# A change to a kernel

A Trainium2 kernel in raw Bass. Each change is traced through the code before it is run; then its result is given, and at the end why.

## The inputs

From the reference program:

~~~python
D_MODEL = 1024
BATCH = 1
SEQ = 256
DEPTH = 1
DEC_BATCH = 1
DEC_SEQ = 256
PAST_LEN = 128
PLE_DIM = 256
EPS = 1e-6
CONV_K = 4
SSD_HEADS = 16
SSD_HEAD_DIM = 64
SSD_INNER = SSD_HEADS * SSD_HEAD_DIM
SSD_GROUPS = 4
SSD_STATE = 128
SSD_XBC = SSD_INNER + 2 * SSD_GROUPS * SSD_STATE
SSD_CHUNK = 128
GDN_HEADS = 8
GDN_HEAD_DIM = 128
GDN_INNER = GDN_HEADS * GDN_HEAD_DIM
GDN_CHUNK = 64
PEER_HEADS = 8
PEER_KEYS = 128
PEER_EXPERTS = PEER_KEYS * PEER_KEYS
PEER_QDIM = 256
PEER_TOPK = 16
PEER_BLOCK = 128
IN_SIZES = (SSD_INNER, SSD_XBC, 2 * SSD_HEADS, 3 * GDN_INNER, GDN_INNER, 2 * GDN_HEADS, 2 * GDN_HEADS, D_MODEL, D_MODEL)
IN_COLS = sum(IN_SIZES)
IN_SPLITS = tuple(int(s) for s in np.cumsum(IN_SIZES)[:-1])
kernel_name = 'hybrid_bissd_bigdn_peer_encoder'
~~~

The reference program's inputs, by name, type and shape:

~~~text
x_prompt: float32 [1, 256, 1024]
x_sample: float32 [1, 256, 1024]
p_prompt: float32 [1, 1, 256, 256]
p_sample: float32 [1, 1, 256, 256]
norm_mix: float32 [1, 1024]
w_in: float32 [1, 1024, 9280]
ssd_conv_w: float32 [1, 4, 2048]
ssd_conv_b: float32 [1, 2048]
ssd_a_log: float32 [1, 2, 16]
ssd_dt_bias: float32 [1, 2, 16]
ssd_d: float32 [1, 16]
ssd_norm: float32 [1, 1024]
w_ssd_out: float32 [1, 1024, 1024]
gdn_conv_w: float32 [1, 4, 3072]
gdn_a_log: float32 [1, 2, 8]
gdn_dt_bias: float32 [1, 2, 8]
gdn_norm: float32 [1, 128]
w_gdn_out: float32 [1, 1024, 1024]
w_out: float32 [1, 1024, 1024]
norm_ffn: float32 [1, 1024]
peer_query: float32 [1, 1024, 2048]
peer_keys: float32 [1, 8, 2, 128, 128]
expert_u: float32 [1, 16384, 1024]
expert_v: float32 [1, 16384, 1024]
norm_ple: float32 [1, 1024]
w_ple_gate: float32 [1, 1024, 1024]
w_ple_proj: float32 [1, 256, 1024]
norm_final: float32 [1024]
~~~

## The kernel

This version passes the check below. Parts that the changes do not touch are left out, as marked.

~~~python
import collections
import numpy as np
import concourse.bass as bass
from concourse import mybir
from concourse.alu_op_type import AluOpType as ALU
ACT = mybir.ActivationFunctionType
AX = mybir.AxisListType
F32 = mybir.dt.float32
F32R = mybir.dt.float32r
U32 = mybir.dt.uint32
P = 128
SEQS = 2
L = 256
T = SEQS * L
TT = T // P
# ... lines 16 to 29 left out
DENSE = 3
TD = DENSE * P
PICK = T // P - DENSE
# ... lines 33 to 74 left out
    def take(self, name, shape, dt=F32):
        size = 4 * int(np.prod(shape[1:]))
        size += -size % 32
        assert self.at + size <= self.end, (name, self.at + size - self.end)
        t = self.nc.alloc_sbuf_tensor_at(f"{name}_sb", shape, dt, offset=self.at)
        self.at += size
        return t
def bits32(x):
    return x.bitcast(F32)
# ... lines 84 to 86 left out
AT_XT, AT_OG, AT_CH, AT_WORK, AT_END = 57.25, 73.25, 89.25, 169.25, 222.5
# ... lines 88 to 93 left out
def build(nc, ins, outs):
# ... lines 95 to 100 left out
    def region(start, end):
        return Region(nc, base + int(start * KB), base + int(end * KB))
    m.sem, m.region = sem, region
    m.held = {e.engine: nc.alloc_semaphore(name=n) for e, n in ((nc.scalar, "act_passed_a_wait"), (nc.gpsimd, "pool_passed_a_wait"), (nc.vector, "dve_passed_a_wait"))}
    r = region(0, AT_XT)
# ... lines 106 to 113 left out
    m.nh = r.take("n_high", [P, KT, T], F32R)
    m.nl = r.take("n_low", [P, KT, T], F32R)
# ... lines 116 to 118 left out
    m.ps = nc.alloc_psum_tensor("ps", [P, 8, CW], F32)
    m.gate_pre = nc.dram_tensor("gate_pre", (SIDE, P, T), F32, kind="Internal").ap()
# ... lines 121 to 142 left out
class NormT:
    def __init__(self, nc, m, region, tag, col):
        self.nc, self.m, self.col = nc, m, col
        self.xs = region.take(f"{tag}_scaled", [P, TT, D])
# ... lines 147 to 149 left out
    def act(self, act, ready=lambda tt: None, between=lambda: None):
        m = self.m
        for tt in range(TT):
            ready(tt)
            act.activation(self.xs[:, tt, :], m.h[:, tt, :], ACT.Square,
# ... lines 155 to 158 left out
        for kt in range(KT):
            act.wait_ge(self.turned, kt + 1)
            act.activation(m.nh[:, kt, :], m.ps[:, kt, :], ACT.Copy,
                           scale=m.colp[:, self.col + kt:self.col + kt + 1]).then_inc(self.high_done, 1)
    def dve(self, dve):
# ... lines 164 to 171 left out
        for kt in range(KT):
            dve.wait_ge(self.high_done, kt + 1)
            dve.scalar_tensor_tensor(m.nl[:, kt, :], m.ps[:, kt, :], m.colp[:, self.col + kt:self.col + kt + 1],
                                     bits32(m.nh[:, kt, :]), ALU.mult, ALU.subtract).then_inc(self.out_done, 1)
    def pe(self, pe):
        m = self.m
        for tt in range(TT):
            pe.wait_ge(self.scaled, tt + 1)
            for kt in range(KT):
                last = pe.transpose(m.ps[:, kt, tt * P:(tt + 1) * P], self.xs[:, tt, kt * P:(kt + 1) * P], sq(m, "eye"))
                if tt == TT - 1:
                    last.then_inc(self.turned, 1)
class NormTiles(NormT):
    def act(self, act, ready=lambda tt: None, between=lambda: None):
        m = self.m
        def squares(tt):
            ready(tt)
            act.activation(self.xs[:, tt, :], m.h[:, tt, :], ACT.Square,
                           accum_out=m.stat[:, 0, tt:tt + 1]).then_inc(self.sq_done, 1)
        def root(tt):
            act.wait_ge(self.ms_done, tt + 1)
            act.activation(m.stat[:, 2, tt:tt + 1], m.stat[:, 1, tt:tt + 1], ACT.Sqrt).then_inc(self.root_done, 1)
        squares(0)
        for tt in range(1, TT):
            squares(tt)
            root(tt - 1)
        root(TT - 1)
        between()
        for kt in range(KT):
            act.wait_ge(self.turned, kt + 1)
            act.activation(m.nh[:, kt, :], m.ps[:, kt, :], ACT.Copy,
                           scale=m.colp[:, self.col + kt:self.col + kt + 1]).then_inc(self.high_done, 1)
    def dve(self, dve, ready=lambda: None):
        m, st = self.m, Steps(dve, self.vec)
        def mean(tt):
            dve.wait_ge(self.sq_done, tt + 1)
            dve.tensor_scalar(m.stat[:, 1, tt:tt + 1], m.stat[:, 0, tt:tt + 1], 1.0 / D, EPS, ALU.mult, ALU.add).then_inc(self.ms_done, 1)
        def scale(tt):
            dve.wait_ge(self.root_done, tt + 1)
            st.done(dve.reciprocal(m.stat[:, 0, tt:tt + 1], m.stat[:, 2, tt:tt + 1]))
            dve.tensor_scalar(self.xs[:, tt, :], m.h[:, tt, :], m.stat[:, 0, tt:tt + 1], None,
                              ALU.mult).then_inc(self.scaled, 1)
        mean(0)
        for tt in range(1, TT):
            mean(tt)
            scale(tt - 1)
        scale(TT - 1)
        ready()
        for kt in range(KT):
            dve.wait_ge(self.high_done, kt + 1)
            dve.scalar_tensor_tensor(m.nl[:, kt, :], m.ps[:, kt, :], m.colp[:, self.col + kt:self.col + kt + 1],
                                     bits32(m.nh[:, kt, :]), ALU.mult, ALU.subtract).then_inc(self.out_done, 1)
def mixer_stages(nc, m):
    m.xt = m.region(AT_XT, AT_OG).take("ssd_tokens", [P, TT, D])
    at = lambda tile, name, dt: m.region(AT_CH + 2 * tile, AT_CH + 2 * tile + 8).take(f"first_{name}", [P, KT // 2, CW], dt)
    m.first_w, m.first_low, m.first_high = at(CH_K, "weights", F32), at(CH_K, "low", F32R), at(CH_Q, "high", F32R)
    m.og = m.region(AT_OG, AT_CH).take("gdn_tokens", [P, TT, D])
    m.ch = m.region(AT_CH, AT_WORK).take("channels", [P, N_CONV, T])
    r = m.region(AT_END - 4.25, AT_END)
    m.small = r.take("small", [P, TT, 64])
    m.decay = r.take("decay", [P, TT, 48])
    m.edk = r.take("gdn_decays", [P, 4, TT, 16])
    m.ned = r.take("gdn_neg_decay", [P, 2, TT, 16])
    for stage in (project_stage, ssd_stage, gdn_stage):
        stage(nc, m)
        end_stage(nc, m)
def log1p_coeffs():
    return [1.0 / (2 * n + 1) for n in range(0, 10)]
CH_X, CH_K, CH_V, CH_Q, CH_B, CH_C = 0, 8, 16, 24, 32, 36
def project_stage(nc, m):
    m.vt = m.ch[:, CH_X:CH_X + 8, :].rearrange("p (t a) n -> p t (a n)", t=TT)
    m.kt = m.ch[:, CH_V:CH_V + 8, :].rearrange("p (t a) n -> p t (a n)", t=TT)
    norm = NormTiles(nc, m, m.region(AT_CH, AT_WORK), "mix_norm", COL_MIX)
    x_in = [m.sem(f"tokens{tt}_loaded") for tt in range(TT)]
# ... lines 246 to 252 stand in the diff
    FIRST = (CH_K, CH_Q)
    NORMS_AT = [c + NH + LAG for c in FIRST]
    SPREAD_AT = [t + 3 for t in NORMS_AT]
    DECAYS_AT = NORMS_AT[0] + 1
    small_r, w_r, split_r = m.region(AT_XT, AT_OG), m.region(AT_OG, AT_CH), m.region(AT_WORK, AT_END - 4.25)
    w = w_r.take("w_slots", [P, 2, KT, CC])
    tmp = small_r.take("small_tmp", [P, 5, TT, 48])
    ws = small_r.take("w_small", [P, KT, 64])
    wsh, wsl = small_r.take("w_small_high", [P, KT, 64], F32R), small_r.take("w_small_low", [P, KT, 64], F32R)
# ... lines 262 to 268 stand in the diff
    norms_h, norms_l = (split_r.take(f"norms_{x}", [P, T], F32R) for x in ("high", "low"))
    strip = split_r.take("column_strip", [P, NH - 1 + P + 25], F32R)
    rows = split_r.take("row_selectors", [P, NH, P], F32R)
    w_in = [m.sem(f"w_slot{j}_loaded") for j in range(2)]
    part_in = [m.sem(f"w_first{h}_loaded") for h in range(2)]
    part_high, part_low = m.sem("w_first_high_done"), m.sem("w_first_low_done")
    ws_in, small_high, small_low = m.sem("w_small_loaded"), m.sem("w_small_high"), m.sem("w_small_low")
    high, low = m.sem("w_high_done"), m.sem("w_low_done")
    prod, taps0, conv, active = m.sem("channels_product"), m.sem("centre_tap"), m.sem("other_taps"), m.sem("channels_active")
    dve_s, gate_steps, act_small, dve_small = (m.sem(x) for x in ("conv_dve_steps", "small_dve_steps", "small_act", "small_dve"))
    exped, gate_out = m.sem("small_exps"), m.sem("gdn_decay_products")
    small_prod, small_out = m.sem("small_product"), m.sem("small_copied")
    small_staged, small_turned = m.sem("small_staged"), m.sem("small_turned")
    squared, summed, rooted, inverted, spread, scaled = (
        m.sem(x) for x in ("qk_squared", "qk_summed", "qk_rooted", "qk_inverted", "qk_spread", "qk_scaled"))
    split_h, split_l = m.sem("norms_high_done"), m.sem("norms_low_done")
    squared_h, squared_l = m.sem("qk_squares_high"), m.sem("qk_squares_low")
    made, zeroed = m.sem("selectors_made"), m.sem("strip_zeroed")
    turned, copied = m.sem("turned"), [m.sem(f"turned_copied_{x}") for x in ("act", "dve")]
    par = m.colp[:, COL_CONV:COL_MIX].rearrange("p (c k) -> p c k", k=5)
    HALF = KT // 2
    def laid(t):
        return t if t < CH_K else t + 16 if t < CH_V else t + 16 if t < CH_Q else t - 8 if t < CH_B else t - 24
    def tap(t, k):
        return par[:, laid(t), k:k + 1]
    def weights_of(c):
        return m.ins["w_conv"][laid(2 * c) // 2].rearrange("p (k n) -> p k n", n=CC)
    def turns_behind(t):
        for n, first in enumerate((CH_X + 6, CH_V + 6, CH_V + 14)):
            if first <= t < first + 8:
                return [8 * n + t - first]
        return []
    def turn(g):
        n, r = divmod(g, 8)
        half, tt = divmod(r, TT)
        return (CH_X, CH_V, CH_K)[n], (m.xt, m.vt, m.kt)[n], half, tt
    def head_of(t):
        for n, c in enumerate(FIRST):
            if c <= t < c + NH:
                return n * NH + t - c
        return None
    def spreads_behind(t):
        if SPREAD_AT[0] <= t < SPREAD_AT[0] + NH:
            return [t - SPREAD_AT[0]]
        k = 2 * (t - SPREAD_AT[1])
        return [NH + n for n in (k, k + 1) if 0 <= n < NH] if t < N_CONV else [NH + n for n in range(max(k, 0), NH)]
    def spread_bank(n):
        return 5 if n < NH else 4 + n % 2
    with nc.Block() as block:
        @block.sync
        def _(sp):
            def tokens(tt):
                x = m.ins["x_prompt"] if tt < TS else m.ins["x_sample"]
                sp.dma_start(m.h[:, tt, :], x[0, (tt % TS) * P:(tt % TS + 1) * P, :]).then_inc(x_in[tt], 16)
            def load(c):
                sp.dma_start(w[:, c % 2, :, :], weights_of(c)).then_inc(w_in[c % 2], 16)
            sq_src = m.ins["squares"].rearrange("p (n c) -> p n c", c=P)
            tokens(0)
            tokens(1)
            sp.dma_start(m.sq[:, 0, :], sq_src[:, 0, :]).then_inc(eye_in, 16)
            sp.dma_start(m.colp[:, :], m.ins["column_params"]).then_inc(col_in, 16)
            tokens(2)
            tokens(3)
            for h in range(2):
                ks = slice(h * HALF, (h + 1) * HALF)
                sp.dma_start(w[:, 0, ks, :], weights_of(0)[:, ks, :]).then_inc(part_in[h], 16)
            sp.dma_start(ws[:, :, :], m.ins["w_small"].rearrange("p (k n) -> p k n", n=64)).then_inc(ws_in, 16)
            load(1)
            sp.dma_start(m.rowp[:, :], m.ins["row_params"].broadcast_to([P, ROWS])).then_inc(const_in, 16)
            sp.dma_start(m.sq[:, 1:len(SQUARES), :], sq_src[:, 1:len(SQUARES), :]).then_inc(const_in, 16)
            sp.wait_ge(part_low, 2)
            load(2)
            for c in range(3, CHUNKS):
                sp.wait_ge(low, c - 2)
                load(c)
        @block.gpsimd
        def _(pool):
            pool.memset(m.eps[:, :], EPS)
            pool.memset(bits32(strip[:, :]), 0.0).then_inc(zeroed, 1)
            pool.wait_ge(zeroed, 1)
            pool.memset(bits32(strip[:, NH - 1:NH]), 1.0).then_inc(made, 1)
            for h in range(2):
                ks = slice(h * HALF, (h + 1) * HALF)
                pool.wait_ge(part_high, h + 1)
                pool.tensor_tensor(wl[:, 0, ks, :], w[:, 0, ks, :], bits32(wh[:, 0, ks, :]), ALU.subtract).then_inc(part_low, 1)
            pool.wait_ge(small_high, 1)
            pool.tensor_tensor(wsl[:, :, :], ws[:, :, :], bits32(wsh[:, :, :]), ALU.subtract).then_inc(small_low, 1)
            for c in range(1, CHUNKS):
                pool.wait_ge(high, c)
                pool.tensor_tensor(wl[:, c % 2, :, :], w[:, c % 2, :, :], bits32(wh[:, c % 2, :, :]), ALU.subtract).then_inc(low, 1)
# ... lines 359 to 362 left out
        def _(pe):
            def tile_product(t, ready=lambda k: None):
# ... lines 365 to 368 left out
                if t >= BANKS:
                    pe.wait_ge(conv, t - BANKS + 1)
                products(pe, m.ps[:, t % BANKS, :], [(wh[:, j, k, f], wl[:, j, k, f]) for k in range(KT)],
# ... lines 372 to 374 left out
                if k % HALF == 0:
                    pe.wait_ge(part_low, k // HALF + 1)
            def spreads(t):
                for n in spreads_behind(t):
                    if n == 0:
                        pe.wait_ge(made, 2)
                        pe.wait_ge(act_small, 1)
                    if n % NH == 0:
                        pe.wait_ge(split_l, n // NH + 1)
                    if n >= 1:
                        pe.wait_ge(scaled, n if n <= NH else n - 1)
                    for last, part in enumerate((norms_h, norms_l)):
                        ins = pe.matmul(m.ps[:, spread_bank(n), :], rows[:, n % NH, :], part[:, :], start=last == 0, stop=last == 1)
                    ins.then_inc(spread, 1)
            pe.wait_ge(eye_in, 16)
            norm.pe(pe)
            for t in range(N_CONV):
                tile_product(t, first if t == 0 else lambda k: None)
                if t == 1:
                    pe.wait_ge(small_low, 1)
                    products(pe, m.ps[0:64, 6, :], [(wsh[:, k, :], wsl[:, k, :]) for k in range(KT)],
                             [(m.nh[:, k, :], m.nl[:, k, :]) for k in range(KT)]).then_inc(small_prod, 1)
                if t == 2:
                    pe.wait_ge(small_staged, 1)
                    for tt in range(TT):
                        last = pe.transpose(m.ps[:, 7, tt * 64:(tt + 1) * 64], small_t[:, tt * P:(tt + 1) * P], sq(m, "eye")[0:64, 0:64])
                    last.then_inc(small_turned, 1)
                k = head_of(t - LAG)
                if k is not None:
                    if k == 0:
                        pe.wait_ge(made, 1)
                    if k == NH:
                        pe.wait_ge(rooted, 1)
                    pe.wait_ge(squared_l, k + 1)
                    j = k % NH
                    column = strip[:, NH - 1 - j:NH - 1 - j + P]
                    pe.matmul(m.ps[:, 4, :], column, s2_high[:, k % SQUARED, :], start=j == 0, stop=False)
                    pe.matmul(m.ps[:, 4, :], column, s2_low[:, k % SQUARED, :], start=False, stop=j == NH - 1).then_inc(summed, 1)
                if t == DECAYS_AT:
                    pe.wait_ge(const_in, 32)
                    pe.wait_ge(dve_small, 1)
                    g = m.decay[:, :, 32:48]
                    for n, mask in enumerate(("le", "ge", "gt", "lt")):
                        last = pe.matmul(m.ps[:, 5, n * 64:(n + 1) * 64], sq(m, mask), g, start=True, stop=True)
                    last.then_inc(gate_out, 1)
                spreads(t)
                for g in turns_behind(t):
                    base, _, half, tt = turn(g)
                    if base == CH_K:
                        pe.wait_ge(scaled, 4 * half + 4)
                    else:
                        pe.wait_ge(active, base + 4 * half + 4)
                    if g >= 2:
                        pe.wait_ge(copied[g % 2], g // 2)
                    for a in range(4):
                        last = pe.transpose(m.ps[:, 6 + g % 2, a * P:(a + 1) * P],
                                            m.ch[:, base + half * 4 + a, tt * P:(tt + 1) * P], sq(m, "eye"))
                    last.then_inc(turned, 1)
            spreads(N_CONV)
        @block.scalar
        def _(act):
            def split(c):
                act.wait_ge(w_in[c % 2], 16 * (c // 2 + c % 2))
                act.activation(wh[:, c % 2, :, :], w[:, c % 2, :, :], ACT.Copy).then_inc(high, 1)
            def first_weights():
                for h in range(2):
                    ks = slice(h * HALF, (h + 1) * HALF)
                    act.wait_ge(part_in[h], 16)
                    act.activation(wh[:, 0, ks, :], w[:, 0, ks, :], ACT.Copy).then_inc(part_high, 1)
                act.wait_ge(col_in, 16)
            def silu(t):
                ct = m.ch[:, t, :]
                act.wait_ge(conv, t + 1)
                act.activation(ct, ct, ACT.Silu).then_inc(active, 1)
# ... lines 449 to 459 stand in the diff
                        _, out, half, tt = turn(g)
                        act.wait_ge(turned, g + 1)
                        act.activation(out[:, tt, half * CW:(half + 1) * CW], m.ps[:, 6, :], ACT.Copy).then_inc(copied[0], 1)
            norm.act(act, lambda tt: act.wait_ge(x_in[tt], 16), first_weights)
            split(1)
            act.wait_ge(ws_in, 16)
            act.activation(wsh[:, :, :], ws[:, :, :], ACT.Copy).then_inc(small_high, 1)
            for t in range(N_CONV):
                if t:
                    copies(t - 1)
                if t == 2:
                    act.wait_ge(small_prod, 1)
                    act.activation(small_t[:, :], m.ps[0:64, 6, :], ACT.Copy).then_inc(small_staged, 1)
                if t == 3:
                    act.wait_ge(small_turned, 1)
                    act.activation(m.small[:, :, :], m.ps[:, 7, 0:TT * 64].rearrange("p (t n) -> p t n", n=64),
                                   ACT.Copy).then_inc(small_out, 1)
                act.wait_ge(prod, t + 1)
                act.activation(m.ch[:, t, :], m.ps[:, t % BANKS, :], ACT.Identity, bias=tap(t, 4), scale=tap(t, 2)).then_inc(taps0, 1)
                if t % 2 == 1 and t // 2 + 2 < CHUNKS:
                    split(t // 2 + 2)
                if t:
                    silu(t - 1)
                if t == 3:
                    act.wait_ge(const_in, 32)
                    act.activation(tab[:, :], m.rowp[:, ROW_ALOG:ROW_ALOG + 48], ACT.Exp).then_inc(exped, 1)
                    act.wait_ge(gate_steps, 3)
                    act.activation(tmp[:, 2, :, :], tmp[:, 1, :, :], ACT.Exp).then_inc(exped, 1)
                    act.wait_ge(small_out, 1)
                    act.activation(m.small[:, :, 48:64], m.small[:, :, 48:64], ACT.Sigmoid)
                for n in range(2):
                    if t == NORMS_AT[n]:
                        act.wait_ge(summed, (n + 1) * NH)
                        act.activation(norms[:, :], m.ps[:, 4, :], ACT.Sqrt, bias=m.eps[:, 0:1]).then_inc(rooted, 1)
                    if t == NORMS_AT[n] + 1:
                        act.wait_ge(inverted, n + 1)
                        act.activation(norms_h[:, :], norms[:, :], ACT.Copy).then_inc(split_h, 1)
                if t == DECAYS_AT + 1:
                    act.wait_ge(gate_out, 1)
                    act.activation(m.edk[:, :, :, :], m.ps[:, 5, 0:256].rearrange("p (a t n) -> p a t n", a=4, n=16),
                                   ACT.Exp).then_inc(act_small, 1)
            silu(N_CONV - 1)
            copies(N_CONV - 1)
        @block.vector
        def _(dve):
            st, sm = Steps(dve, dve_s), Steps(dve, gate_steps)
            bias = m.rowp[:, ROW_BIAS:ROW_BIAS + 48].unsqueeze(1).broadcast_to([P, TT, 48])
            z, nz, e, s, q = (tmp[:, n, :, :] for n in range(5))
            def gates_first():
                dve.wait_ge(small_out, 1)
                dve.wait_ge(const_in, 32)
                sm.done(dve.tensor_tensor(z, m.small[:, :, 0:48], bias, ALU.add))
                sm.done(dve.tensor_scalar(nz, z, -1.0, None, ALU.mult))
                sm.done(dve.tensor_tensor(nz, nz, z, ALU.min))
            def gates_second():
                dve.wait_ge(exped, 2)
                sm.done(dve.tensor_scalar(nz, e, 2.0, None, ALU.add))
                sm.done(dve.reciprocal(nz, nz))
                sm.done(dve.tensor_tensor(s, e, nz, ALU.mult))
                sm.done(dve.tensor_tensor(e, s, s, ALU.mult))
                co = log1p_coeffs()
                sm.done(dve.tensor_scalar(q, e, co[-1], None, ALU.mult))
                for c in co[-2:0:-1]:
                    sm.done(dve.scalar_tensor_tensor(q, q, c, e, ALU.add, ALU.mult))
                sm.done(dve.scalar_tensor_tensor(q, q, co[0], s, ALU.add, ALU.mult))
                sm.done(dve.tensor_scalar(z, z, 0.0, None, ALU.max))
                sm.done(dve.scalar_tensor_tensor(m.small[:, :, 0:48], q, 2.0, z, ALU.mult, ALU.add))
                sm.done(dve.tensor_scalar(tab[:, :], tab[:, :], -1.0, None, ALU.mult))
                dve.tensor_tensor(m.decay[:, :, :], m.small[:, :, 0:48], tab[:, :].unsqueeze(1).broadcast_to([P, TT, 48]),
                                  ALU.mult).then_inc(dve_small, 1)
            def copies(t):
                for g in turns_behind(t):
                    if g % 2 == 1:
                        _, out, half, tt = turn(g)
                        dve.wait_ge(turned, g + 1)
                        dve.tensor_copy(out[:, tt, half * CW:(half + 1) * CW], m.ps[:, 7, :]).then_inc(copied[1], 1)
            def scale(n):
                dve.wait_ge(spread, n + 1)
                c = m.ch[:, FIRST[n // NH] + n % NH, :]
                dve.scalar_tensor_tensor(c, c, 1.0 if n < NH else GDN_D ** -0.5, m.ps[:, spread_bank(n), :],
                                         ALU.mult, ALU.mult).then_inc(scaled, 1)
            norm.dve(dve, lambda: dve.wait_ge(col_in, 16))
            for t in range(N_CONV):
                if t == 3:
                    gates_first()
                if t == 4:
                    gates_second()
                for n in range(2):
                    if t == NORMS_AT[n] + 1:
                        dve.wait_ge(rooted, n + 1)
                        dve.reciprocal(norms[:, :], norms[:, :]).then_inc(inverted, 1)
                    if t == NORMS_AT[n] + 2:
                        dve.wait_ge(split_h, n + 1)
                        dve.tensor_tensor(norms_l[:, :], norms[:, :], bits32(norms_h[:, :]), ALU.subtract).then_inc(split_l, 1)
                if t == DECAYS_AT + 2:
                    dve.wait_ge(act_small, 1)
                    dve.tensor_scalar(m.ned[:, :, :, :], m.edk[:, 0:2, :, :], -1.0, None, ALU.mult)
                if t:
                    copies(t - 1)
                    for n in spreads_behind(t - 1):
                        scale(n)
                y = m.ch[:, t, :].rearrange("p (s l) -> p s l", l=L)
                x = m.ps[:, t % BANKS, :].rearrange("p (s l) -> p s l", l=L)
                k = head_of(t - LAG)
# ... lines 564 to 570 stand in the diff
                    xx = x[:, :, 0:L - lo] if lo else x[:, :, hi:L]
                    op = dve.scalar_tensor_tensor(yy, xx, tap(t, k), yy, ALU.mult, ALU.add)
                    if n < 2:
                        st.done(op)
                    else:
                        op.then_inc(conv, 1)
            copies(N_CONV - 1)
            for t in (N_CONV - 1, N_CONV):
                for n in spreads_behind(t):
                    scale(n)
class SideGates:
    PER = 2
    TRIPS = 4
    def __init__(self, m, tag, first, second=None):
        self.m, self.first, self.two = m, first, second is not None
        r = m.h_region()
        self.w = r.take(f"{tag}_gate_w", [P, KT, P])
        slots = [[x.take(f"{tag}_gate_{part}{n}", [P, KT, P], F32R) for part in ("high", "low")] for n, x in enumerate((r, second)) if x]
        self.wh, self.wl = ([slots[b % len(slots)][part] for b in range(self.PER)] for part in range(2))
        self.out = r.take(f"{tag}_gate_out", [P, T])
        self.loaded, self.high_done, self.low_done, self.filled, self.copied, self.stored = (
            m.sem(f"{tag}_gate_{x}") for x in ("loaded", "high_done", "low_done", "product", "copied", "stored"))
    def sp(self, sp, beside=lambda q: None):
        n = self.PER * self.TRIPS
        sp.sem_inc(self.stored, 16)
        def load(q):
            chunk, f = divmod(self.first + q, 4)
            a, half = divmod(chunk, 2)
            src = self.m.ins["w_gates"][4 * a + 2 + half].rearrange("p (k n) -> p k n", n=CW)[:, :, f * P:(f + 1) * P]
            sp.dma_start(self.w[:, :, :], src).then_inc(self.loaded, 16)
        load(0)
        for q in range(n):
            if q + 1 < n:
                sp.wait_ge(self.low_done, q + 1)
                load(q + 1)
            sp.wait_ge(self.copied, q + 2)
            sp.dma_start(self.m.gate_pre[self.first + q], self.out[:, :]).then_inc(self.stored, 16)
            beside(q)
        sp.wait_ge(self.stored, 16 * (n + 1))
    def high(self, act, i, b):
        hold(act, self.m, self.loaded, i * (16 * self.PER) + 16 * (b + 1))
        if not self.two:
            hold(act, self.m, self.filled, i * self.PER + (b + 1))
        elif i or b:
            act.wait_ge(self.filled, i * self.PER + b)
        act.activation(self.wh[b][:, :, :], self.w[:, :, :], ACT.Copy).then_inc(self.high_done, 1)
    def low(self, dve, i, b):
        dve.wait_ge(self.high_done, i * self.PER + (b + 1))
        dve.tensor_tensor(self.wl[b][:, :, :], self.w[:, :, :], bits32(self.wh[b][:, :, :]), ALU.subtract).then_inc(self.low_done, 1)
    def copy(self, act, i, b):
        hold(act, self.m, self.filled, i * self.PER + (b + 2))
        hold(act, self.m, self.stored, i * (16 * self.PER) + 16 * (b + 1))
        act.activation(self.out[:, :], self.m.ps[:, 7, :], ACT.Copy).then_inc(self.copied, 1)
    def pe(self, pe, i, b, first, last):
        m = self.m
        if first == 0:
            pe.wait_ge(self.low_done, i * self.PER + (b + 1))
            pe.wait_ge(self.copied, i * self.PER + (b + 1))
        for n in range(first, last):
            k, part = divmod(n, 3)
            ins = pe.matmul(m.ps[:, 7, :], (self.wl if part == 2 else self.wh)[b][:, k, :], (m.nl if part == 1 else m.nh)[:, k, :],
                            start=n == 0, stop=n == 3 * KT - 1)
        if last == 3 * KT:
            ins.then_inc(self.filled, 1)
def ssd_stage(nc, m):
    regions = [m.region(AT_OG, AT_CH), m.region(AT_WORK, AT_END - 4.25)]
    e = [regions[1].take(f"mix{s}", [P, 2, 3, SSD_R, P]) for s in range(SEQS)]
    per = lambda name, shape: [regions[s].take(f"{name}{s}", shape) for s in range(SEQS)]
    sems = lambda name: [m.sem(f"ssd_{name}{s}") for s in range(SEQS)]
    steps_h, steps_l = ([regions[s].take(f"decay_steps_{x}{s}", [P, TS, SSD_R, P], F32R) for s in range(SEQS)] for x in ("high", "low"))
    dec_h, dec_l = (regions[0].take(f"decay_{x}", [P, TT, 2 * SSD_H], F32R) for x in ("high", "low"))
    masks = regions[1].take("ssd_masks", [P, 3, P], F32R)
    mask_of = {name: masks[:, n, :] for n, name in enumerate(("gt", "lt", "ones"))}
    split_high, split_low = m.sem("decay_high"), m.sem("decay_low")
    sc, xd = per("masked_scores", [P, 2, 3, P]), per("x_dt", [P, 2, TS, SSD_R, SSD_P])
# ... lines 646 to 652 left out
    with nc.Block() as block:
# ... lines 654 to 657 left out
        def _(act):
            act.activation(dec_h[:, :, :], m.decay[:, :, 0:2 * SSD_H], ACT.Copy).then_inc(split_high, 1)
            for name, mask in mask_of.items():
                last = act.activation(mask, sq(m, name), ACT.Copy)
            last.then_inc(split_high, 1)
            act.sem_inc(side.copied, 1)
            def low_steps(g, d, s):
                act.wait_ge(summed[s], g * 2 + d + 1)
                mask = sq(m, "ge" if d else "le")
                for t in range(TS):
                    for h in range(SSD_R):
                        col = g * SSD_R + d * SSD_H + h
                        last = act.activation(steps_l[s][:, t, h, :], mask, ACT.Copy, scale=bits32(dec_l[:, TS * s + t, col:col + 1]))
# ... lines 671 to 690 left out
        def _(pool):
            pool.wait_ge(split_high, 1)
            for g in range(SSD_G):
                for d in range(2):
                    mask = sq(m, "ge" if d else "le").unsqueeze(1).broadcast_to([P, SSD_R, P])
                    for s in range(SEQS):
                        pool.wait_ge(summed[s], g * 2 + (d + 1))
                        for t in range(TS):
                            col = bits32(dec_h[:, TS * s + t, g * SSD_R + d * SSD_H:(g + 1) * SSD_R + d * SSD_H]).unsqueeze(2)
# ... lines 700 to 744 left out
        def _(dve):
            st = Steps(dve, dve_s)
            dve.wait_ge(split_high, 1)
            dve.tensor_tensor(dec_l[:, :, :], m.decay[:, :, 0:2 * SSD_H], bits32(dec_h[:, :, :]), ALU.subtract).then_inc(split_low, 1)
# ... lines 749 to 786 left out
def gdn_stage(nc, m):
# ... lines 788 to 792 left out
    spare = m.region(AT_CH + 2 * CH_B, AT_CH + 2 * N_CONV)
    work = m.region(AT_WORK, AT_END - 4.25)
# ... lines 795 to 830 left out
    with nc.Block() as block:
# ... lines 832 to 851 left out
        def _(act):
            act.sem_inc(side.copied, 1)
            with act.Fori(0, TRIPS) as i:
                for u in U:
                    hh, s = lanes[u]
                    hold(act, m, ks_done[u], i + 1)
                    for n, base in enumerate((CH_K, CH_Q)):
                        last = act.activation(kq[u][:, n:n + 1, :], m.ch[:, bass.ds(i * HEADS + (hh + base), 1), s * L:(s + 1) * L],
                                              ACT.Copy)
# ... lines 861 to 865 left out
                for u in U:
                    act.wait_ge(kq_done[u], i + 1)
                    kk = whole(u).rearrange("p (c a n) -> p c a n", c=2, a=2)
                    act.activation(both(vn[u]), kk[:, :, 1, :], ACT.Copy).then_inc(qk_copied[u], 1)
                    hold(act, m, out_done[u], i + 1)
                    act.activation(invs[u][:, :, :], pair(sq(m, "eye")), ACT.Copy).then_inc(eye_laid[u], 1)
                for u in U:
                    hh, s = lanes[u]
                    for n, it in enumerate(first):
                        t = TS * s + it % 2
                        scale = m.edk[:, 2 + n, t, bass.ds(i * HEADS + (hh + n * GDN_H), 1)]
                        last = act.activation(kd[u][:, n, :], m.kt[:, t, bass.ds(i * (HEADS * P) + hh * P, P)], ACT.Copy, scale=scale)
                    last.then_inc(kd_done[u], 1)
                for lv in range(NL):
                    for u in U:
                        act.wait_ge(y_done[u], i * NL + (lv + 1))
                        act.activation(y[u], whole4(u)[:, 2:4, :], ACT.Copy).then_inc(y_copied[u], 1)
# ... lines 883 to 885 left out
                def new_values(u, n, it):
                    beta = m.small[:, TS * lanes[u][1] + it % 2, bass.ds(i * HEADS + (48 + lanes[u][0] + it // 2 * GDN_H), 1)]
                    return act.activation(vn[u][:, it, :], part4(u)[:, n, :], ACT.Copy, scale=beta)
# ... lines 889 to 894 left out
                for u in U:
                    act.wait_ge(s_done[u], i + 1)
                    act.activation(st8[u], both(whole4(u)), ACT.Copy).then_inc(s_copied[u], 1)
# ... lines 898 to 903 left out
            for k in range(KT // 2):
                act.wait_ge(piece_in[k], 16)
                act.activation(m.first_high[:, k, :], m.first_w[:, k, :], ACT.Copy).then_inc(piece_high, 1)
# ... lines 907 to 930 left out
        def _(dve):
# ... lines 932 to 938 left out
            with dve.Fori(0, TRIPS) as i:
# ... lines 940 to 942 left out
                for u in U:
# ... lines 944 to 950 left out
                    st.done(dve.scalar_tensor_tensor(both(at[u]), both(at[u]), -1.0, at[u][:, 2:4, :], ALU.mult, ALU.subtract))
# ... lines 952 to 992 left out
            for k in range(KT // 2):
                dve.wait_ge(piece_high, k + 1)
                dve.tensor_tensor(m.first_low[:, k, :], m.first_w[:, k, :], bits32(m.first_high[:, k, :]), ALU.subtract)
# ... lines 996 to 1084 left out
class Stream:
# ... lines 1086 to 1102 left out
    def high(self, act, n):
# ... lines 1104 to 1109 left out
        act.activation(self.wh[:, j, :, :], self.w[:, j, :, :], ACT.Copy).then_inc(self.high_done, 1)
    def low(self, eng, n):
        j = n % 2
        eng.wait_ge(self.high_done, n + 1 - self.ready)
        eng.tensor_tensor(self.wl[:, j, :, :], self.w[:, j, :, :], bits32(self.wh[:, j, :, :]),
                          ALU.subtract).then_inc(self.low_done, 1)
# ... lines 1116 to 1151 left out
def merge_programs(m):
# ... lines 1153 to 1159 left out
    over = m.region(AT_XT, AT_CH)
    mh, ml = over.take("merged_high", [P, KT, T], F32R), over.take("merged_low", [P, KT, T], F32R)
    r = m.region(AT_CH, AT_END)
    yh, yl = r.take("mixer_high", [P, KT, T], F32R), r.take("mixer_low", [P, KT, T], F32R)
    mT = r.take("merged", [P, KT, T])
# ... lines 1165 to 1171 left out
    (silu, gated, squared, reduced, meaned, rooted, dve_s, scaled, turned, t_high, t_out, sig, mixed, m_high, m_low, added) = (
        m.sem(f"merge_{x}") for x in ("silu", "z_multiplied", "squared", "reduced", "meaned", "rooted", "dve_steps", "scaled",
# ... lines 1174 to 1222 left out
    def scalar(act):
        def squares(a, first):
            for tt in range(TT):
# ... lines 1226 to 1228 left out
                act.activation(sqs[:, tt % 2, :], y[a][:, tt, :], ACT.Square).then_inc(squared, 1)
# ... lines 1230 to 1250 left out
        for a in range(2):
            for kt in range(KT):
                act.wait_ge(turned, KT * a + kt + 1)
                col = COL_GDNN if a else COL_SSDN + kt
                act.activation(yh[:, kt, :], m.ps[:, kt, :], ACT.Copy, scale=m.colp[:, col:col + 1]).then_inc(t_high, 1)
            for n in range(2):
                stream.act(act, FIRST[a] + n, lambda: sigmoids(2 * a + n))
                if a:
                    for f in range(4):
                        act.wait_ge(mixed, 8 + 4 * n + f + 1)
                        act.activation(mh[:, 4 * n + f, :], mT[:, 4 * n + f, :], ACT.Copy).then_inc(m_high, 1)
        stream.act(act, OUT, lambda: None)
    def vector(dve):
        st = Steps(dve, dve_s)
        def reduce(a, first):
            for tt in range(TT):
                dve.wait_ge(squared, first + tt + 1)
# ... lines 1268 to 1294 left out
        for a in range(2):
            for kt in range(KT):
                dve.wait_ge(t_high, KT * a + kt + 1)
                col = COL_GDNN if a else COL_SSDN + kt
                dve.scalar_tensor_tensor(yl[:, kt, :], m.ps[:, kt, :], m.colp[:, col:col + 1], bits32(yh[:, kt, :]),
                                         ALU.mult, ALU.subtract).then_inc(t_out, 1)
            if a == 0:
                scale(1)
            for n in range(2):
# ... lines 1304 to 1312 left out
                if a:
                    for f in range(4):
                        dve.wait_ge(m_high, 4 * n + f + 1)
                        dve.tensor_tensor(ml[:, 4 * n + f, :], mT[:, 4 * n + f, :], bits32(mh[:, 4 * n + f, :]),
                                          ALU.subtract).then_inc(m_low, 1)
# ... lines 1318 to 1321 left out
def expert_stages(nc, m):
    g_dense = m.g_dense
    a_dense = nc.dram_tensor("a_dense", (PEER_K, P, T), F32, kind="Internal").ap()
    m.scores = m.region(AT_SCORES, AT_SCORES + 32).take("key_scores", [P, TT, NHZ, PEER_K])
    sel = m.region(AT_SCORES, AT_SCORES + KB_SELECTED)
# ... lines 1327 to 1331 left out
class FfnNorm(NormT):
    def act(self, act, merge):
        m = self.m
        for tt in range(TT):
            act.wait_ge(merge.added, TT + tt + 1)
            act.activation(self.xs[:, tt, :], m.h[:, tt, :], ACT.Square,
# ... lines 1338 to 1340 left out
        for kt in range(KT):
            act.wait_ge(self.turned, kt + 1)
            act.activation(m.nh[:, kt, :], m.ps[:, kt, :], ACT.Copy,
                           scale=m.colp[:, self.col + kt:self.col + kt + 1]).then_inc(self.high_done, 1)
    def dve(self, dve, merge):
# ... lines 1346 to 1365 left out
        for kt in range(KT):
            dve.wait_ge(self.high_done, kt + 1)
            dve.scalar_tensor_tensor(m.nl[:, kt, :], m.ps[:, kt, :], m.colp[:, self.col + kt:self.col + kt + 1],
                                     bits32(m.nh[:, kt, :]), ALU.mult, ALU.subtract).then_inc(self.out_done, 1)
# ... lines 1370 to 1385 left out
class Query:
    def __init__(self, nc, m, merge):
        self.m, self.merge = m, merge
        weights, r = m.region(AT_SCORES + 32, AT_SCORES + 32 + 3 * 16), m.region(AT_END - KB_DOWN, AT_END)
        self.stream = Stream(m, weights, weights, "query", [m.ins["peer_query"][n] for n in range(4)])
        self.norm = FfnNorm(nc, m, m.region(AT_SCORES + 32 + 3 * 16, AT_END), "ffn_norm", COL_FFN)
        self.qT = r.take("queries", [P, NHZ, T])
# ... lines 1393 to 1433 left out
    def act(self, act, split):
# ... lines 1435 to 1438 left out
        def copies(p):
            for f in range(4):
                g = 4 * p + f
                act.wait_ge(self.stream.prod, g + 1)
                act.activation(self.qT[:, g, :], self.m.ps[:, g % 8, :], ACT.Copy).then_inc(self.q_out, 1)
# ... lines 1444 to 1447 left out
        for g in range(4, 4 * TT):
            act.wait_ge(self.scored, g + 1)
            act.activation(self.scores_of(g), self.m.ps[:, g % 8, :], ACT.Copy).then_inc(self.out_act, 1)
# ... lines 1451 to 1458 left out
def up_stage(nc, m, g_dense, a_dense, down, opening, merge):
# ... lines 1460 to 1475 left out
    r = m.region(AT_SCORES + 32, AT_END - KB_DOWN)
    take = lambda name, shape, dt=F32: r.take(f"up_{name}", shape, dt)
    u, uh, ul = take("u", [P, RING, KT, P]), take("u_high", [P, RING, KT, P], F32R), take("u_low", [P, RING, KT, P], F32R)
    av = take("gelu", [P, RING, T])
# ... lines 1480 to 1497 left out
    def vector(dve):
# ... lines 1499 to 1501 left out
        def low_part():
            j, n = split[0], split[0] % RING
            dve.wait_ge(high, j + 1)
            dve.tensor_tensor(ul[:, n, :, :], u[:, n, :, :], bits32(uh[:, n, :, :]), ALU.subtract).then_inc(low, 1)
# ... lines 1506 to 1529 left out
        for c, (tt, h0, h1) in enumerate(ORDER):
# ... lines 1531 to 1551 left out
            dve.tensor_tensor(gate, best[:, h0:h1, :], top1, ALU.subtract).then_inc(maxed, 1)
# ... lines 1553 to 1572 left out
            st.done(dve.scalar_tensor_tensor(at_f[:, ks], at_f[:, ks], float(TD if tt < DENSE else T),
# ... lines 1574 to 1660 left out
    def scalar(act):
        act.sem_inc(gelu, RING)
        def split(j):
            n = j % RING
            act.wait_ge(u_in[n], 16 * (j // RING + 1))
            act.activation(uh[:, n, :, :], u[:, n, :, :], ACT.Copy).then_inc(high, 1)
# ... lines 1667 to 1697 left out
class FirstBlock:
# ... lines 1699 to 1705 left out
    def value_high(self, act, j):
        act.activation(self.vh[:, j, :], self.v[:, j, :], ACT.Copy).then_inc(self.v_high, 1)
    def weight_high(self, act, j):
        act.wait_ge(self.weighed, j + 1)
        act.activation(self.wh[:, j, :], self.a[:, j, :], ACT.Copy).then_inc(self.w_high, 1)
    def value_low(self, dve, j):
        dve.wait_ge(self.v_high, j + 1)
        dve.tensor_tensor(self.vl[:, j, :], self.v[:, j, :], bits32(self.vh[:, j, :]), ALU.subtract).then_inc(self.v_low, 1)
# ... lines 1714 to 1718 left out
    def weight_lows(self, dve):
        for j in range(DOWN_J):
            dve.wait_ge(self.w_high, j + 1)
            dve.tensor_tensor(self.wl[:, j, :], self.a[:, j, :], bits32(self.wh[:, j, :]), ALU.subtract).then_inc(self.w_low, 1)
class DownLoads:
    def __init__(self, nc, m, g_dense, a_dense):
        r = m.region(AT_END - KB_DOWN, AT_END)
# ... lines 1726 to 1737 left out
def down_stage(nc, m, down, g_dense, a_dense):
# ... lines 1739 to 1741 left out
    BANKS = 2 * DENSE
    r = m.region(AT_SCORES + KB_SELECTED, AT_END - KB_DOWN)
    take = lambda name, shape, dt=F32: r.take(f"down_{name}", shape, dt)
# ... lines 1745 to 1750 left out
    r = m.region(AT_SCORES + 80, AT_END - KB_DOWN)
    wp = take("w_ple_proj", [P, 2, KP, CW])
    wh[0], wl[0] = (take(f"w0_{x}", [P, JB, TD], F32R) for x in ("high", "low"))
    pT, odd = take("p_t", [P, KP, T]), take("odd_rows_sum", [P, PICK, D])
# ... lines 1755 to 1757 left out
    o = m.region(AT_END - KB_DOWN + 32, AT_END)
# ... lines 1759 to 1767 left out
    (bank_done, whole, sq_done, ms_done, root_done, scaled, turned, n_high, n_low, high, low, gates, gate, p_done, added, squared,
     meaned, rooted, y_done, stored, p_in, gain_in, dve_s) = (
        ple(x) for x in ("bank_done", "tile_whole", "squares_done", "mean_done", "root_done", "scaled_done", "turned", "high_done",
                         "low_done", "w_high_done", "w_low_done", "gate_products", "gate", "projected", "added", "squared",
# ... lines 1772 to 1787 left out
    with nc.Block() as block:
        @block.sync
        def _(sp):
# ... lines 1791 to 1804 left out
            sp.dma_start(pT[:, :, :], m.ins["p_t"].rearrange("p (k t) -> p k t", t=T)).then_inc(p_in, 16)
# ... lines 1806 to 1849 left out
        def _(dve):
# ... lines 1851 to 1857 left out
            def split(i, b):
                n = i * 2 + b
                for j in range(JB):
                    dve.wait_ge(v_high, n * JB + (j + 1))
                    dve.tensor_tensor(vl[b][:, j, :], v[:, b, j, :], bits32(vh[b][:, j, :]), ALU.subtract).then_inc(v_low, 1)
                    dve.wait_ge(w_high, n * JB + (j + 1))
                    dve.tensor_tensor(wl[b][:, j, :], a[:, b, j, :], bits32(wh[b][:, j, :]), ALU.subtract).then_inc(w_low, 1)
# ... lines 1865 to 1909 left out
            def weights_low(n):
                for k in range(PIECES):
                    dve.wait_ge(high, n * PIECES + k + 1)
                    ks = slice(k * PIECE, (k + 1) * PIECE)
                    dve.tensor_tensor(pwl[n][:, ks, :], pw[n][:, ks, :], bits32(pwh[n][:, ks, :]), ALU.subtract).then_inc(low, 1)
            def normed_low(x):
                t = slice(TILE_ORDER[x] * P, (TILE_ORDER[x] + 1) * P)
                for b in range(2):
                    dve.wait_ge(n_high, 2 * x + b + 1)
                    dve.tensor_tensor(m.nl[:, 4 * b:4 * b + 4, t], turn_bank(x, b), bits32(m.nh[:, 4 * b:4 * b + 4, t]),
                                      ALU.subtract).then_inc(n_low, 1)
# ... lines 1921 to 1927 left out
            def final_mean(x):
                dve.wait_ge(squared, TT + x + 1)
# ... lines 1930 to 1968 left out
            dve.wait_ge(squared, LAST_GATE + 1)
# ... lines 1970 to 1981 left out
        def _(act):
# ... lines 1983 to 1985 left out
            for j in range(JB):
                act.activation(vh[1][:, j, :], v[:, 1, j, :], ACT.Copy).then_inc(v_high, 1)
                act.wait_ge(weighed, JB + j + 1)
                act.activation(wh[1][:, j, :], a[:, 1, j, :], ACT.Copy).then_inc(w_high, 1)
            with act.Fori(1, NB // 2) as i:
                for b in range(2):
                    act.wait_ge(v_in[b], i * 16 + 16)
                    act.wait_ge(prod, i * 2 + (b + 1))
                    for j in range(JB):
                        act.activation(vh[b][:, j, :], v[:, b, j, :], ACT.Copy).then_inc(v_high, 1)
                        act.wait_ge(weighed, i * (2 * JB) + (b * JB + j + 1))
                        act.activation(wh[b][:, j, :], a[:, b, j, :], ACT.Copy).then_inc(w_high, 1)
            def weights_high(n):
                act.wait_ge(w_in[n], 16)
                for k in range(0, KT, PIECE):
                    act.activation(pwh[n][:, k:k + PIECE, :], pw[n][:, k:k + PIECE, :], ACT.Copy).then_inc(high, 1)
            def stats(x):
                act.wait_ge(whole, x + 1)
                act.activation(xs[:, x % 2, :], m.h[:, TILE_ORDER[x], :], ACT.Square, accum_out=m.stat[:, 0, x:x + 1]).then_inc(sq_done, 1)
                act.wait_ge(ms_done, x + 1)
                act.activation(m.stat[:, 2, x:x + 1], m.stat[:, 1, x:x + 1], ACT.Sqrt).then_inc(root_done, 1)
            def normed_high(x):
                act.wait_ge(turned, x + 1)
                t = slice(TILE_ORDER[x] * P, (TILE_ORDER[x] + 1) * P)
                for b in range(2):
                    act.activation(m.nh[:, 4 * b:4 * b + 4, t], turn_bank(x, b), ACT.Copy).then_inc(n_high, 1)
# ... lines 2012 to 2016 left out
            def squares(g, c=slice(0, CW)):
                n, x = divmod(g, TT)
                act.wait_ge(added, g + 1)
                act.activation(pw[0][:, g, c], m.h[:, TILE_ORDER[x], n * CW + c.start:n * CW + c.stop], ACT.Square,
                               accum_out=fin[:, n, x:x + 1]).then_inc(squared, 1)
# ... lines 2022 to 2031 left out
            act.wait_ge(bank_done, BANKS)
# ... lines 2033 to 2055 left out
        def _(pe):
# ... lines 2057 to 2067 left out
            def block_products(i, b, stop=False):
# ... lines 2069 to 2071 left out
                for q in range(BANKS):
# ... lines 2073 to 2075 left out
            for j in range(JB):
                pe.wait_ge(v_low, j + 1)
                pe.wait_ge(w_low, j + 1)
                for q in range(BANKS):
# ... lines 2080 to 2115 left out
            for q in range(BANKS):
# ... lines 2117 to 2136 left out
def layouts(**a):
# ... lines 2138 to 2140 left out
    cols = lambda v: v.reshape(-1, P).T
# ... lines 2142 to 2157 left out
    d = {
        "x_prompt": f["x_prompt"], "x_sample": f["x_sample"],
        "p_t": np.concatenate([f["p_prompt"][0, 0], f["p_sample"][0, 0]], axis=0).T.reshape(PLE // P, P, T).transpose(1, 0, 2)
# ... lines 2161 to 2185 left out
~~~

## The check

Each version is built for the chip and then run in the instruction-level simulator with its race detector on. The run must end, and the outputs must be finite and agree with the reference within bounds. A version can fail by a data race, a semaphore race, a deadlock, NaN or inf, wrong values, a read of memory that it has not written, or a refusal by the build. The simulator fills memory that was never written with NaN and refuses most reads of bytes that still belong to an earlier tile.

## Change 1, to the kernel above

~~~diff
--- before.py
+++ after.py
@@ -246,7 +246,8 @@
     eye_in, col_in, const_in = m.sem("eye_loaded"), m.sem("columns_loaded"), m.sem("constants_loaded")
     CC = 2 * P
     CHUNKS = N_CONV // 2
-    BANKS = 4
+    BANKS = 3
+    SQUARE_BANK = 3
     NH = GDN_H
     SQUARED = 2
     LAG = 2
@@ -262,7 +263,6 @@
     tab = small_r.take("a_coefficients", [P, 48])
     small_t = small_r.take("small_t", [64, T])
     s2_low = m.region(AT_WORK, AT_WORK + 4).take("squares_low", [P, SQUARED, T], F32R)
-    s2 = split_r.take("squares_of", [P, SQUARED, T])
     s2_high = m.h_region().take("squares_high", [P, SQUARED, T], F32R)
     wh, wl = split_r.take("w_high", [P, 2, KT, CC], F32R), split_r.take("w_low", [P, 2, KT, CC], F32R)
     norms = split_r.take("norms_of", [P, T])
@@ -449,11 +449,13 @@
                 k = head_of(t)
                 if k is not None:
                     act.wait_ge(active, t + 1)
+                    if k:
+                        act.wait_ge(squared_l, k)
+                    act.activation(m.ps[:, SQUARE_BANK, :], ct, ACT.Square).then_inc(squared, 1)
+                    act.wait_ge(squared, k + 1)
                     if k >= SQUARED:
                         act.wait_ge(summed, k - SQUARED + 1)
-                    act.activation(s2[:, k % SQUARED, :], ct, ACT.Square).then_inc(squared, 1)
-                    act.wait_ge(squared, k + 1)
-                    act.activation(s2_high[:, k % SQUARED, :], s2[:, k % SQUARED, :], ACT.Copy).then_inc(squared_h, 1)
+                    act.activation(s2_high[:, k % SQUARED, :], m.ps[:, SQUARE_BANK, :], ACT.Copy).then_inc(squared_h, 1)
             def copies(t):
                 for g in turns_behind(t):
                     if g % 2 == 0:
@@ -564,7 +566,7 @@
                 if k is not None:
                     dve.wait_ge(squared_h, k + 1)
                     j = k % SQUARED
-                    dve.tensor_tensor(s2_low[:, j, :], s2[:, j, :], bits32(s2_high[:, j, :]), ALU.subtract).then_inc(squared_l, 1)
+                    dve.tensor_tensor(s2_low[:, j, :], m.ps[:, SQUARE_BANK, :], bits32(s2_high[:, j, :]), ALU.subtract).then_inc(squared_l, 1)
                 dve.wait_ge(taps0, t + 1)
                 for n, (k, lo, hi) in enumerate(((0, 2, 0), (1, 1, 0), (3, 0, 1))):
                     yy = y[:, :, lo:L - hi]
~~~

### Trace

1. Hunks in order.
 - `BANKS` goes from 4 to 3 and `SQUARE_BANK = 3` appears: convolution products rotate through PSUM banks 0 to 2.
 - `s2 = split_r.take("squares_of", ...)` is removed: 2·512·4 = 4096 bytes, and every later take in `split_r` moves.
 - In `silu`, Square now writes `m.ps[:, 3, :]`, a `squared_l` wait is added, the `summed` wait moves below, and Copy reads bank 3.
 - The vector subtract reads bank 3 in place of `s2`.

2. Are the operands legal? ScalarE writes fp32 to PSUM, which the Trainium skill's PSUM page allows. The vector `tensor_tensor` has one PSUM input, bank 3, and one SBUF input, `s2_high`; that page allows one PSUM tensor input. One bank holds 512 fp32 values, equal to `T`.

3. Does anything else use bank 3 meanwhile? `norm` transposes into all 8 banks, but its reads finish before the products that consume all of `nh` and `nl`. The first Square waits on `conv` 9. Other printed users name banks 4, 5, 6 and 7. Tile 3 now writes bank 0 after `conv` ≥ 1, and tile 12 after `conv` ≥ 10. DVE waits `taps0` before its taps, so ScalarE's read of that bank is covered too.

4. Is bank 3 reused safely? For k = 0 there is no earlier square. For k = 1, ScalarE waits `squared_l` ≥ 1, raised by the DVE subtract of k = 0, itself behind `squared_h` ≥ 1. For k = 8, `head_of(24)` gives 8 and the wait is `squared_l` ≥ 8; for k = 15 it is 15. Both readers are finished each time. Square to Copy is closed by `act.wait_ge(squared, k + 1)`.

5. Can the new wait deadlock? `silu(9)`, k = 1, runs in ScalarE trip 10 and waits for DVE trip 10, which handles k = 0. That subtract precedes DVE's `taps0` wait and needs `squared_h` 1 from ScalarE trip 9. The copies in DVE trip 10 need PE trip 9, whose inputs are older. The last case, `silu(31)`, needs DVE trip 32, before the root wait of trip 35. No cycle appears.

6. Does moving `summed` expose slots? For k = 2 the Copy into `s2_high` slot 0 waits `summed` ≥ 1, so PE has read slot 0. `s2_low` is still written after `squared_h`, hence after that wait.

7. What moved into the removed bytes? `split_r` starts at `AT_WORK`. No printed take from `split_r` stands between its definition and `s2`; the diff supplies the lines there. So `s2` occupied AT_WORK to AT_WORK + 4 KiB. `s2_low` comes from `m.region(AT_WORK, AT_WORK + 4)`: the same bytes, an in-place subtract before the change. Now `wh` is the first take of `split_r`. Its size is 2·8·256·4 = 16384 bytes, slot 0 being the first 8192. `s2_low` therefore lies over `wh[:, 0, 0:4, :]`: slot 0 over k = 0 and 1, slot 1 over k = 2 and 3. `take` checks only the region's end.

8. Are these uses separated in time? At ScalarE trip 9, `split(6)` fills `wh` slot 0, then `silu(8)` raises `squared_h` to 1. At DVE trip 10, `s2_low[:, 0]` overwrites `wh[:, 0, 0:2]`. Pool, after `high` ≥ 6, reads all of `wh[:, 0]` for `wl`. DVE waits only on `squared_h` here, and no printed wait orders it against that Pool read: a read and a write of the same bytes, unordered.

9. PE is hit also. Tile 12 uses chunk 6, slot 0, and reads the weights that trips 10 and 11 replaced with square residues. At DVE trip 12, k = 2 writes `s2_low[:, 0]` again after `squared_h` ≥ 3, raised in ScalarE trip 11; PE reads `wh` for tile 12 before its own `squared_l` ≥ 3 wait. That pair is unordered as well. The second group, tiles 24 to 31, repeats the pattern.

10. Ranking: bank 3 itself is well ordered. The lost 4 KiB lets `wh` slide under the fixed-address `s2_low`. The values would be wrong too, but the unordered Pool read against the DVE write at k = 0 is met first and does not depend on a particular schedule. The expected failure is a data race in SBUF.

Verdict before the run: it fails with a data race (chance of passing: 4 in 100).

### Result

The version failed with a data race.

~~~text
RaceCondition: Single-core race (core 0)
WRITE(squares_low_sb_77) without proper synchronization with prior op READ(w_high_sb_79) which is Pool instruction #18, but this WRITE is only synchronized with Pool instructions through #15.
Prior Instruction I-162 :  PL TensorTensor wait:S[w_high_done]>=6 out=[dt.float32r@w_low_sb_80_set:[[4096, 128], [1, 2048]]] in=[dt.float32@w_slots_sb_70_set:[[4096, 128], [1, 2048]], dt.float32@w_high_sb_79_set:[[4096, 128], [1, 2048]]] op=AluOpType.subtract  update:S[w_low_done]++1
Current Instruction I-2061 : DVE TensorTensor wait:S[qk_squares_high]>=1 out=[dt.float32r@squares_low_sb_77_set:[[1024, 128], [1, 512]]] in=[dt.float32@ps_set+1536:[[4096, 128], [1, 512]], dt.float32@squares_high_sb_78_set:[[1024, 128], [1, 512]]] op=AluOpType.subtract  update:S[qk_squares_low]++1
~~~

## Trying a fix

Steps 7 and 8 found this. The message's write to squares_low_sb_77 at qk_squares_high 1 is the k = 0 subtract; Pool instruction #18, at w_high_done 6, still reads w_high_sb_79, and DVE is ordered only through #15. Taking s2_low from split_r itself reserves the lost 4096 bytes.

~~~diff
--- before.py
+++ after.py
@@ -263,5 +263,5 @@
     tab = small_r.take("a_coefficients", [P, 48])
     small_t = small_r.take("small_t", [64, T])
-    s2_low = m.region(AT_WORK, AT_WORK + 4).take("squares_low", [P, SQUARED, T], F32R)
+    s2_low = split_r.take("squares_low", [P, SQUARED, T], F32R)
     s2_high = m.h_region().take("squares_high", [P, SQUARED, T], F32R)
     wh, wl = split_r.take("w_high", [P, 2, KT, CC], F32R), split_r.take("w_low", [P, 2, KT, CC], F32R)
~~~

The first take of split_r is now s2_low, 2·512·4 = 4096 bytes, just what s2 took, so wh and every later take return to their passing addresses and the region's total is as before. Squares stay in bank 3. The remaining risk is a fault hidden behind the race: three convolution banks or the squared_l wait. Tile 3 waits conv 1, and each silu wait needs only the early part of the same DVE trip, so neither weighs much. Chance of passing: 93 in 100.

The patched version passed the check.

The pass confirms that the patch cures the fault: `s2_low` has bytes of its own, and no wait was added. It also shows that bank 3 and three convolution banks hold under the simulator, though the patched version was not run on a chip. It gives up the 4096 bytes that deleting `s2` had freed, so `split_r` totals what it did at the start.

## Why change 1 failed

The deciding rule comes from the code: `take` advances only its own `Region` and asserts only that region's end, so two regions may cover the same bytes. Before the change `s2` filled exactly the range of `s2_low`, and `wh` began beyond it. A chip would be harmed: PE passes `squared_l` >= 2 in trip 11, before the tile 12 products read the overwritten slot. A chip was not run.

The trace in hindsight. The forecast was right. Step 7 decided it by seeing that the removed take had kept `wh` out of the fixed range of `s2_low`, and step 8 named the very pair that the run reported; both hold. Step 3 leans on left-out lines of `tile_product` for the order between the norm's bank reads and later products. The failing run does not settle the bank 3 doubts, but the patched version keeps that bank's sharing and waits, and the check accepts them. The PE fault of step 9 is absent there, since the squares and `wh` no longer share bytes.

To carry over. When a change deletes a take from a region, work out which later buffers slide into its bytes and whether any separately made region with a fixed address covers the same range. An alias that was harmless over the deleted buffer may land on one with other readers or writers.
